# A change to a kernel

A Trainium2 kernel in Tile. Each change is traced through the code before it is run; then its result is given, and at the end why.

## The inputs

From the reference program:

~~~python
D_MODEL = 1024
BATCH = 1
SEQ = 1024
DEPTH = 2
HEAD_DIM = 64
A_WIDTH = D_MODEL // 2
A_HEADS = A_WIDTH // HEAD_DIM
CHUNK = 128
B_WIDTH = D_MODEL // 2
CONV_WIDTH = 31
IN_WIDTH = 2 * A_WIDTH + 2 * B_WIDTH
ATTN_HEADS = D_MODEL // HEAD_DIM
DILATED_PATTERNS = ((128, 1), (512, 4), (2048, 16))
BLOCK = 128
ROPE_THETA = 10000.0
D_FF = 2816
FFN_CONV_WIDTH = 3
EPS = 1e-6
NEG = -1e30
kernel_name = 'hybrid_gmlp_conformer_dilated_attn_block'
_drawn_inputs = setup_inputs
def setup_inputs(seed: int = 0) -> dict:
    key = jax.random.key(seed)
    keys = iter(jax.random.split(key, 32))
    n_even = (DEPTH + 1) // 2
    n_odd = DEPTH // 2
    f32 = jnp.float32
    def nrm(shape, scale):
        return jax.random.normal(next(keys), shape, f32) * scale
    def gain(shape):
        return 1.0 + nrm(shape, 0.02)
    return {
        'x': nrm((BATCH, SEQ, D_MODEL), 1.0),
        'even_norm_g': gain((n_even, D_MODEL)),
        'even_w_in': nrm((n_even, D_MODEL, IN_WIDTH), D_MODEL ** -0.5),
        'even_b_in': nrm((n_even, IN_WIDTH), 0.02),
        'even_v_ln_g': gain((n_even, A_WIDTH)),
        'even_v_ln_b': nrm((n_even, A_WIDTH), 0.02),
        'even_w_s': nrm((n_even, A_HEADS, CHUNK, CHUNK), CHUNK ** -0.5),
        'even_b_s': gain((n_even, A_HEADS, CHUNK)),
        'even_conv_w': nrm((n_even, CONV_WIDTH, B_WIDTH), CONV_WIDTH ** -0.5),
        'even_conv_b': nrm((n_even, B_WIDTH), 0.02),
        'even_conv_ln_g': gain((n_even, B_WIDTH)),
        'even_conv_ln_b': nrm((n_even, B_WIDTH), 0.02),
        'even_w_out': nrm((n_even, A_WIDTH + B_WIDTH, D_MODEL), (A_WIDTH + B_WIDTH) ** -0.5),
        'odd_norm_g': gain((n_odd, D_MODEL)),
        'odd_w_qkv': nrm((n_odd, D_MODEL, 3 * D_MODEL), D_MODEL ** -0.5),
        'odd_w_o': nrm((n_odd, D_MODEL, D_MODEL), D_MODEL ** -0.5),
        'ffn_norm_g': gain((DEPTH, D_MODEL)),
        'ffn_w_up': nrm((DEPTH, D_MODEL, 2 * D_FF), D_MODEL ** -0.5),
        'ffn_conv_w': nrm((DEPTH, FFN_CONV_WIDTH, 2 * D_FF), FFN_CONV_WIDTH ** -0.5),
        'ffn_conv_b': nrm((DEPTH, 2 * D_FF), 0.02),
        'ffn_w_down': nrm((DEPTH, D_FF, D_MODEL), D_FF ** -0.5),
        'final_norm_g': gain((D_MODEL,)),
    }
def setup_inputs(seed=0):
    import zlib
    import numpy as np
    out = dict(_drawn_inputs(seed))
    spreads = {}
    factors = {'even_norm_g': 3.247,
     'even_b_in': 3.333,
     'even_v_ln_g': 8.0,
     'even_v_ln_b': 8.0,
     'even_b_s': 6.438,
     'even_conv_b': 3.103,
     'even_conv_ln_g': 5.223,
     'even_conv_ln_b': 6.072,
     'odd_norm_g': 8.0,
     'ffn_norm_g': 3.229,
     'ffn_conv_b': 3.214,
     'final_norm_g': 2.74}
    for name, (base, spread) in spreads.items():
        noise = np.random.default_rng([zlib.crc32(name.encode()), seed]).standard_normal(out[name].shape)
        drawn = base * np.exp(spread * noise) if base else spread * noise
        out[name] = jnp.asarray(drawn.astype(out[name].dtype))
    for name, factor in factors.items():
        out[name] = (out[name] * factor).astype(out[name].dtype)
    return out
~~~

## The kernel

This version passes the check below. Parts that the changes do not touch are left out, as marked.

~~~python
from collections import deque
from contextlib import ExitStack
import numpy as np
import concourse.bass as bass
import concourse.tile as tile
from concourse import mybir
from concourse.masks import make_identity
from concourse._compat import with_exitstack
F32 = mybir.dt.float32
F32R = mybir.dt.float32r
AF = mybir.ActivationFunctionType
ALU = mybir.AluOpType
P = 128
D = 1024
S = 1024
NT = S // P
KT = D // P
HALF = 512
DEPTH = 2
AW = 512
NC4 = AW // P
A_HEADS = 8
CONV_W = 31
HD = 64
D_FF = 2816
NPAIR = D_FF // P
EPS = 1e-6
NEG = -1e30
O_LOW = 3
O_LOW_LAST = 16
O_LAND = 4
X_O_AT = 19
# ... lines 33 to 39 stand in the diff
YB_AT = 3
T_SLACK = 5.0
DMA_STEPS = 8
NORM_POOL = 6
N_EXTRA = 4
N_EXTRA2 = 2
NORM_MORE = {"ffn0": (0,) * NT, "attn": (0, 0, 0, -1, 0, 1, 2, 2), "ffn1": (2,) * 7 + (4,)}
V_LAG = 9
# ... lines 48 to 57 stand in the diff
U_AHEAD = 16
U_NEXT = 2
V_SLACK = 2.5
LAST_RATE = 0.6
H_TILES = 14
S_TILES = 23
NKP = NPAIR // 2
D_TAIL = 6
RAMP_AT = 56
W_SUMS_FROM = 4
W_SUMS_UP = 9
W_SUMS_AT = 20
START_AT = 8
N_PLAIN = 2
ROTATE = (1, 6, 7, 8, 9, 10)
ROTATE_FIRST = (1, 4, 3, 5, 6, 7)
class Ticker:
# ... lines 75 to 78 left out
    def after(self, n, fn, late=0):
        self.due.setdefault(self.t + n, []).append((late, len(self.due), fn))
    def tick(self, n=1):
        for _ in range(n):
            self.t += 1
            for _, _, fn in sorted(self.due.pop(self.t, []), key=lambda e: e[0]):
                fn()
            for h in self.hooks:
                h()
    def until(self, cond):
        guard = 0
        while not cond():
            self.tick()
            guard += 1
            assert guard < 10000
    def drain(self):
        while self.due:
            self.tick()
# ... lines 97 to 113 left out
def block_kernel(ctx, tc, io, out):
    nc = tc.nc
    ctx.enter_context(tc.manual_schedule())
    tk = Ticker()
    vec = Meter(nc.vector, 0.10, 1.06e-3)
    pool = Meter(nc.gpsimd, 0.12, 2.25e-3)
    tk.hooks.append(lambda: (vec.step(1.34), pool.step(1.3)))
    after, tick = tk.after, tk.tick
    cpool = ctx.enter_context(tc.tile_pool(name="cpool", bufs=1))
# ... lines 123 to 133 left out
    def stile(shape=(P, D), dt=F32, name="s"):
        return spool.tile(list(shape), dt, tag="s", name=nm(name))
    def bank(name="ps"):
        return pspool.tile([P, HALF], F32, tag="ps", name=nm(name))
# ... lines 138 to 145 left out
    ident = cpool.tile([P, P], F32, tag="ident", name="ident")
    make_identity(nc, ident)
    mhalf = cpool.tile([P, 4], F32, tag="mhalf", name="mhalf")
    nc.gpsimd.memset(mhalf, -0.5)
    def param(key, shape, l=None):
        t = cpool.tile(list(shape), F32, tag=key, name=nm(key))
        nc.sync.dma_start(t, io[key] if l is None else io[key][l])
# ... lines 153 to 155 left out
    def hi_of(hi, src):
        nc.scalar.copy(hi, src)
    def lo_of(lo, src, hi, eng=None):
        (eng or vec).tensor_tensor(lo, src, f32v(hi), op=ALU.subtract)
    def split(src, hi, lo, eng=None):
        hi_of(hi, src)
        lo_of(lo, src, hi, eng)
    class Weights:
        def __init__(self, groups):
# ... lines 165 to 168 left out
            self.raws = deque()
            self.parts = deque()
            self.lo_eng = None
            self.lo_at = 1
# ... lines 173 to 176 left out
                self.nf += 1
                self.raws.append(raw)
        def split_next(self, now=False):
            if not self.raws:
                self.fetch()
            if not self.raws:
                return
            raw = self.raws.popleft()
            hi, lo = hpair([P, D], "w")
            hi_of(hi, raw)
            def low():
                lo_of(lo, raw, hi, self.lo_eng)
                self.fetch()
            if now:
                low()
            else:
                after(self.lo_at, low)
            self.parts.append((hi, lo))
        def take(self, spread, delay=0):
            n = self.sizes[self.gi]
            self.gi += 1
            while len(self.parts) < n:
                self.split_next(True)
            ws = [self.parts.popleft() for _ in range(n)]
            if self.gi < len(self.sizes):
                left = self.sizes[self.gi] - len(self.parts)
                for i in range(left):
                    after(1 + delay + i * spread, self.split_next)
            return ws
    def mm3(out_ap, st, mv, first, last):
        nc.tensor.matmul(out_ap, st[0], mv[0], start=first, stop=False)
        nc.tensor.matmul(out_ap, st[0], mv[1], start=False, stop=False)
        nc.tensor.matmul(out_ap, st[1], mv[0], start=False, stop=last)
    def col(i):
        return slice(i, i + 1)
    def inv_sqrt_seed(sm, v, y0):
        pool.tensor_tensor(sm[:, y0], sm[:, v], mhalf[:, :v.stop - v.start], op=ALU.pow)
    def inv_sqrt_newton(sm, v, y0, t, y):
        if t.stop - t.start == 1:
            vec.scalar_tensor_tensor(sm[:, t], sm[:, v], sm[:, y0], sm[:, y0],
                                     op0=ALU.mult, op1=ALU.mult)
        else:
            vec.tensor_tensor(sm[:, t], sm[:, v], sm[:, y0], op=ALU.mult)
            vec.tensor_tensor(sm[:, t], sm[:, t], sm[:, y0], op=ALU.mult)
        vec.tensor_scalar(sm[:, t], sm[:, t], -0.5, 1.5, op0=ALU.mult, op1=ALU.add)
        vec.tensor_tensor(sm[:, y], sm[:, y0], sm[:, t], op=ALU.mult)
# ... lines 223 to 229 left out
    def operand(name):
        return tuple(htile([P, 4, HALF], name=name + z) for z in "hl")
    class Normed:
# ... lines 233 to 240 left out
        def at(self, t):
            def pick(k, cs=slice(0, HALF)):
                hi, lo = self.block(t, k // 4)
                return hi[:, k % 4, cs], lo[:, k % 4, cs]
            return pick
        def wait(self, t):
            tk.until(lambda: self.done[t] == 4)
            return self.at(t)
        def wait_tile(self, i):
            tk.until(lambda: self.done[i // 4] > i % 4)
            return self.at(i // 4)
    def rms_start(x_t):
# ... lines 253 to 255 left out
        def mean():
            vec.tensor_scalar(sm[:, 1:2], sm[:, 0:1], 1.0 / D, EPS,
                              op0=ALU.mult, op1=ALU.add)
# ... lines 259 to 262 left out
    def rms_scale(xn, sm, x_t, gb, on_pool):
        if on_pool:
            nc.scalar.activation(xn, x_t, AF.Copy, scale=sm[:, 4:5])
# ... lines 266 to 269 left out
    def norm_tile(i, x_t, gb, hT, on_pool, more=0, at=None):
# ... lines 271 to 274 left out
        def scale():
            rms_scale(st["xn"], st["sm"], x_t, gb, on_pool)
        def c():
            st["root"]()
            scale()
        def d():
            st["ps"] = []
            for b in range(2):
                ps = bank("psn")
                for k in range(4):
                    ks = slice((4 * b + k) * P, (4 * b + k + 1) * P)
                    nc.tensor.transpose(ps[:, k * P:(k + 1) * P], st["xn"][:, ks], ident)
                st["ps"].append(ps)
        def e():
            c0 = (i % 4) * P
            src = st["ps"]
            if hT.raw is not None:
                hT.raw[i] = r = stile([P, 2, HALF], name="xr")
                for b, ps in enumerate(src):
                    nc.scalar.copy(r[:, b, :], ps)
                src = [r[:, b, :] for b in range(2)]
            for b, ps in enumerate(src):
                hh, hl = hT.block(i // 4, b)
                v = ps.rearrange("p (k t) -> p k t", k=4)
                split(v, hh[:, :, c0:c0 + P], hl[:, :, c0:c0 + P])
            hT.done[i // 4] += 1
        if at is not None:
            for (n, late), fn in zip(at, (a, lambda: st["mean"](), lambda: st["root"](), scale, d, e)):
# ... lines 303 to 309 left out
    def by_quarters(hT, ws, outs, begin, done):
        for q in range(4):
# ... lines 312 to 314 left out
            cs = slice(q % 2 * 256, q % 2 * 256 + 256)
            for n, (wh, wl) in enumerate(ws):
                whv = wh.rearrange("p (k c) -> p k c", k=KT)
                wlv = wl.rearrange("p (k c) -> p k c", k=KT)
                if q % 2 == 0:
                    outs[(n, t)] = bank("psu")
                for k in range(KT):
                    mm3(outs[(n, t)][:, cs], (whv[:, k, :], wlv[:, k, :]),
                        x(k, cs), k == 0, k == KT - 1)
                    if k % 4 == 3:
                        yield
            if q % 2:
                for n in range(len(ws)):
                    after(1, lambda n=n, t=t: done(n, t))
    def up_units(hT, ws, outs, done=None):
        for t in range(2):
            x = hT.wait(t)
            for n, (wh, wl) in enumerate(ws):
                whv = wh.rearrange("p (k c) -> p k c", k=KT)
                wlv = wl.rearrange("p (k c) -> p k c", k=KT)
                ps = bank("psu")
                outs[(n, t)] = ps
                for k in range(KT):
                    mm3(ps, (whv[:, k, :], wlv[:, k, :]), x(k), k == 0, k == KT - 1)
                    if k == KT - 1 and done is not None:
                        after(1, lambda n=n, t=t: done(n, t))
                    if k % 2 == 1:
                        yield
# ... lines 343 to 366 stand in the diff
        return (lambda i: hi[:, i * P:(i + 1) * P], lambda i: lo[:, i * P:(i + 1) * P])
    def mix(x_src, hT, then, late, begin):
        accs, conv_todo = [], deque()
        dma_todo, dma_last = {}, {}
# ... lines 371 to 415 stand in the diff
            taps = list(range(CONV_W - 2, -1, -1))
# ... lines 417 to 426 stand in the diff
                start = len(dma_todo[c]) == n - 1
                if start:
                    pool.memset(t[:, :s], 0.0)
                    nc.scalar.activation(t[:, s:], h[:, :S - s], AF.Copy,
                                         scale=cw[:, c, j:j + 1])
                else:
                    nc.scalar.activation(t, h, AF.Copy, scale=cw[:, c, j:j + 1])
                def add():
                    if start:
                        nc.gpsimd.dma_start(sides[c], t)
                    else:
                        nc.gpsimd.dma_start(sides[c][:, s:], t[:, :S - s], accum_op=ALU.add)
                    if not dma_todo[c]:
                        after(CLOSE_AT, close)
                after(1, add)
            def close():
                t = stile(name="side")
                nc.sync.dma_start(t, sides[c])
                def merge():
                    pool.tensor_tensor(acc, t, acc, op=ALU.add)
                    left[0] -= 1
                after(MERGE_STEPS, merge)
            def dve_tap(j):
                s = CONV_W - 1 - j
                vec.scalar_tensor_tensor(
                    acc[:, s:], h[:, :S - s], cw[:, c, j:j + 1], acc[:, s:],
                    op0=ALU.mult, op1=ALU.add)
            left[0] += n > 0
            dma_todo[c] = deque(lambda j=j: dma_tap(j) for j in taps[:n])
            dma_last[c] = tk.t
            conv_todo.append(deque(lambda j=j: dve_tap(j) for j in taps[n:]))
        def background():
            ready = [c for c in dma_todo if dma_todo[c] and tk.t >= dma_last[c] + DMA_STEPS]
            if ready and tk.t >= max(dma_last.values()) + DMA_PACE:
                c = min(ready, key=lambda c: (dma_last[c], c))
                dma_last[c] = tk.t
                dma_todo[c].popleft()()
            while conv_todo and vec.backlog < slack[0]:
                turn[0] = not turn[0] and len(conv_todo) > 1
                todo = conv_todo[turn[0]]
                todo.popleft()()
                if not todo:
                    conv_todo.remove(todo)
        tk.hooks.append(background)
        for c in range(NC4):
            outs, st = {}, {}
            def done(n, t, c=c, outs=outs, st=st):
                if n != 1:
                    return
                sl = slice(t * HALF, (t + 1) * HALF)
                if t == 0:
                    st["sig"], st["h"] = stile(name="sig"), stile(name="h")
                nc.scalar.activation(st["sig"][:, sl], outs[(1, t)], AF.Sigmoid,
                                     bias=b_in[:, 12 + c:13 + c])
                vec.scalar_tensor_tensor(
                    st["h"][:, sl], outs[(0, t)], b_in[:, 8 + c:9 + c], st["sig"][:, sl],
                    op0=ALU.add, op1=ALU.mult)
                if t == 1:
                    queue_conv(c, st["h"])
            ws = weights.take(3, 0 if c else W_DELAY)
            drive(up_units(hT, ws, outs, done) if c else
                  by_quarters(hT, ws, outs, begin, done))
# ... lines 489 to 493 left out
        vhs = [(stile([P, NT, P], F32R, name="vh"), stile([P, NT, P], F32R, name="vl"))
               for _ in range(NC4)]
        v_pair = {}
        def v_chain(i, ps):
# ... lines 498 to 503 left out
            def a():
                vec.tensor_tensor(z, ps, vbi[:, 0, :], op=ALU.add)
# ... lines 506 to 509 left out
            def inv():
                var = sm[:, 12:16].rearrange("p (q e) -> p q e", e=2)[:, :, 1]
                vec.tensor_scalar_add(sm[:, 16:18], var, EPS)
                inv_sqrt_seed(sm, slice(16, 18), slice(18, 20))
            def root():
                inv_sqrt_newton(sm, slice(16, 18), slice(18, 20), slice(20, 22), slice(22, 24))
            def c(e):
# ... lines 517 to 519 left out
                vec.scalar_tensor_tensor(y, y, sm[:, 22 + e:23 + e], vgb[:, 1, :],
                                         op0=ALU.mult, op1=ALU.add)
            def d(e):
                for p4 in range(NC4):
                    hi_of(vhs[p4][0][:, i - 1 + e, :], zs[:, e, p4 * P:(p4 + 1) * P])
            def d2(e):
                for p4 in range(NC4):
                    lo_of(vhs[p4][1][:, i - 1 + e, :], zs[:, e, p4 * P:(p4 + 1) * P],
# ... lines 528 to 537 left out
        ws = weights.take(3)
        weights.lo_at = 2
        after(U_AHEAD, weights.split_next)
        slack[0] = V_SLACK
        for i in range(NT):
            x = hT.wait(i // 4)
            cs = slice((i % 4) * P, (i % 4 + 1) * P)
            ps = bank("psv")
            for k in range(KT):
                wh, wl = ws[k // 2]
                sl = slice((k % 2) * AW, (k % 2 + 1) * AW)
                mm3(ps, x(k, cs), (wh[:, sl], wl[:, sl]), k == 0, k == KT - 1)
                if k % 2 == 1:
                    if k == KT - 1:
                        v_chain(i, ps)
                    tick()
# ... lines 554 to 559 left out
        wsh, wsl = hpair([P, A_HEADS, P], "ws")
        after(4, lambda: hi_of(wsh, wsT_r))
        after(7, lambda: lo_of(wsl, wsT_r, wsh))
        us = {}
        yas = {}
        def mix_pair(c):
            st = {}
            def a():
                vh, vl = vhs[c]
                st["ps"] = []
                for e in range(2):
                    hh = 2 * c + e
                    ps = bank("psm")
                    ch = slice(e * HD, (e + 1) * HD)
                    mm3(ps, (wsh[:, hh, :], wsl[:, hh, :]), (vh[:, :, ch], vl[:, :, ch]),
                        True, True)
                    st["ps"].append(ps)
            def b():
                st["mixed"] = mixed = stile([P, NT, P], name="mixed")
                for e in range(2):
                    hh = 2 * c + e
                    nc.scalar.activation(
                        mixed[:, :, e * HD:(e + 1) * HD],
                        st["ps"][e].rearrange("p (c d) -> p c d", d=HD),
                        AF.Identity, bias=bs[:, hh:hh + 1])
            def d():
                st["pt"] = []
                for t in range(2):
                    pt = bank("pst")
                    for i in range(4):
                        nc.tensor.transpose(pt[:, i * P:(i + 1) * P],
                                            st["mixed"][:, 4 * t + i, :], ident)
                    st["pt"].append(pt)
            def e():
                u = us[c]
                for t in range(2):
                    sl = slice(t * HALF, (t + 1) * HALF)
                    vec.tensor_tensor(u[:, sl], st["pt"][t], u[:, sl], op=ALU.mult)
                yh, yl = hpair([P, S], "ya")
                hi_of(yh, u)
                after(1, lambda: lo_of(yl, u, yh))
                yas[c] = tok_view(yh, yl)
            for n, fn in enumerate((a, b, None, d)):
                if fn:
                    after(MIX_AT + MIX_STEPS * c + n, fn)
# ... lines 605 to 612 stand in the diff
                xb.append(htile([P, 2, D], F32, "x"))
            xs.append(xb[i // 2][:, i % 2, :] if i < 4 else stile(name="x"))
            nc.scalar.dma_start(xs[i], x_src[i * P:(i + 1) * P, :])
        for c in range(NC4):
            outs = {}
            def done(n, t, c=c, outs=outs):
                if t == 0:
                    us[c] = stile(name="u")
                sl = slice(t * HALF, (t + 1) * HALF)
                nc.scalar.activation(us[c][:, sl], outs[(0, t)], AF.Gelu_apprx_tanh,
                                     bias=b_in[:, c:c + 1])
                if t == 1:
                    after(max(1, mixed_at + MIX_AT + MIX_STEPS * c + 4 - tk.t), ends[c])
            if c < NC4 - 1:
                ws = weights.take(2)
                after(U_NEXT, weights.split_next)
            else:
                ws = weights.take(W_OUT_STEPS, W_OUT_DELAY)
                load_x(0)
            drive(up_units(hT, ws, outs, done))
        slack[0] = T_SLACK
        ybs = {}
        def yb_chain(t):
            yns = [None] * 4
            sm = smpool.tile([P, 48], F32, tag="sm4", name=nm("sm4"), bufs=1)
            st = {"ps": []}
            def turn(q):
                i = 4 * t + q
                ps = bank("psc")
                for c in range(NC4):
                    nc.tensor.transpose(ps[:, c * P:(c + 1) * P],
                                        accs[c][:, i * P:(i + 1) * P], ident)
                st["ps"].append(ps)
            def stats(q):
                vec.bn_stats(sm[:, 6 * q:6 * q + 6], st["ps"][q])
                vec.bn_aggr(sm[:, 24 + 2 * q:26 + 2 * q], sm[:, 6 * q:6 * q + 6])
            def inv():
                var = sm[:, 24:32].rearrange("p (q e) -> p q e", e=2)[:, :, 1]
                vec.tensor_scalar_add(sm[:, 32:36], var, EPS)
                inv_sqrt_seed(sm, slice(32, 36), slice(36, 40))
            def root():
                inv_sqrt_newton(sm, slice(32, 36), slice(36, 40), slice(40, 44), slice(44, 48))
# ... lines 655 to 657 left out
            def rows(q):
# ... lines 659 to 661 left out
                nc.scalar.activation(yn, st["ps"][q], AF.Identity,
                                     bias=sm[:, 32 + q:33 + q], scale=sm[:, 44 + q:45 + q])
            def back(cp):
                yb = stile([P, 2, HALF], name="yb")
                pbs = []
                for e in range(2):
                    c = 2 * cp + e
                    pb = bank("psb")
                    for q in range(4):
                        nc.tensor.transpose(pb[:, q * P:(q + 1) * P],
                                            yns[q][:, c * P:(c + 1) * P], ident)
                    pbs.append(pb)
                def act():
                    for e in range(2):
                        c = 2 * cp + e
                        nc.scalar.activation(yb[:, e, :], pbs[e], AF.Silu,
                                             bias=clnb[:, c:c + 1], scale=clng[:, c:c + 1])
                def spl():
                    yh = stile([P, 2, HALF], F32R, name="ybh")
                    yl = stile([P, 2, HALF], F32R, name="ybl")
                    split(yb, yh, yl)
# ... lines 683 to 685 left out
            for q in range(4):
                after(1 + q // 2, lambda q=q: turn(q))
                after(2 + q // 2, lambda q=q: stats(q), 1)
            after(4, inv)
            after(5, root)
            for q in range(4):
                after(6 + q // 2, lambda q=q: rows(q))
            after(8 + 2 * t, lambda: back(0))
            after(9 + 2 * t, lambda: back(1))
        def conv_finished():
            return not left[0] and not conv_todo
        started = []
        def yb_hook():
            if not started and conv_finished():
                started.append(tk.t)
# ... lines 701 to 711 stand in the diff
                    :, c % 2, (i % 4) * P:(i % 4 + 1) * P]
            return pick(0), pick(1)
        late()
        weights.lo_at = 1
        ws, f = weights.take(4), then(xs)
        for t in range(2):
            tk.until(lambda: all((t, cp) in ybs for cp in range(2)))
            drive(down_units([yb_view(k) for k in range(NC4)], ws, xs, f,
                             tiles=range(4 * t, 4 * t + 4)))
        tk.hooks.remove(background)
        tk.hooks.remove(yb_hook)
    class DownOperands:
        A = {"a11": 0, "a12": 1, "a22": 2, "s2": 3, "s3": 4, "s4": 5, "s1": 6}
        B = {"t1": 0, "t3": 1, "t4": 2, "t2": 3}
        def __init__(self, l):
            self.a = dpool.tile([NKP, 7, P, HALF], F32, tag=f"act{l}", name=f"act{l}")
            self.t = dpool.tile([NKP, 4, P, HALF], F32, tag=f"wt{l}", name=f"wt{l}")
            self.w = io["w_down"][l]
            self.rows, self.raw = {}, {}
        def put(self, j, y):
            n = j // 2
            if j % 2 == 0:
                self.rows[n] = y
                nc.sync.dma_start(self.a[n, 0], y[:, 0:HALF])
                return
            a1, a2 = (t.rearrange("p (z c) -> p z c", z=2) for t in (self.rows.pop(n), y))
            self.store(self.a, n, 1, a2)
            def sums():
                pool.tensor_tensor(a2[:, 1, :], a1[:, 1, :], a2[:, 1, :], op=ALU.add)
# ... lines 741 to 747 left out
        def w_fetch(self, n):
            self.raw[n] = [stile([P, 2, HALF], name="wq") for _ in range(2)]
# ... lines 750 to 753 left out
        def w_sums(self, n):
            b1, b2 = self.raw.pop(n)
# ... lines 756 to 760 left out
        def load(self, a, b, n):
            t = stile([P, 2, HALF], name="ab")
            nc.sync.dma_start(t[:, 0, :], self.a[n, self.A[a]])
            if b in self.B:
                src = self.t[n, self.B[b]]
            else:
                k, h = 2 * n + int(b[1]) - 1, int(b[2]) - 1
                src = self.w[k * P:(k + 1) * P, h * HALF:(h + 1) * HALF]
            nc.sync.dma_start(t[:, 1, :], src)
            return t
    def ffn_up(l, acts):
# ... lines 772 to 775 left out
        def fetch(j):
            if j < NPAIR:
                raws[j] = (stile(name="wr"), stile(name="wr"))
                for n in range(2):
                    src = io["w_up"][l, j + n * NPAIR].rearrange("p k c -> p (k c)")
                    nc.sync.dma_start(raws[j][n], src)
        def base(y, c, m, sl):
            nc.scalar.activation(y[:, sl], c, AF.Identity, bias=fcb[:, m:m + 1],
                                 scale=fcw[:, m, 2:3])
        def taps(y, c, before, m, sl):
            for tap in (1, 0):
                s = 2 - tap
                w = fcw[:, m, tap:tap + 1]
                o = sl.start
                if before is not None:
                    vec.scalar_tensor_tensor(
                        y[:, o:o + s], before[:, HALF - s:], w, y[:, o:o + s],
                        op0=ALU.mult, op1=ALU.add)
                vec.scalar_tensor_tensor(
                    y[:, o + s:o + HALF], c[:, :HALF - s], w, y[:, o + s:o + HALF],
                    op0=ALU.mult, op1=ALU.add)
        halves = (slice(0, HALF), slice(HALF, S))
        class Conv:
            def __init__(self, j):
                self.j, self.y, self.c, self.n = j, {}, {}, 0
            def put(self, n, t, c):
# ... lines 802 to 806 left out
                taps(self.y[n], c, self.c.get((n, 0)) if t else None, m, halves[t])
# ... lines 808 to 812 left out
            def gate(self):
                vec.tensor_tensor(self.y[1], self.y[0], self.y[1], op=ALU.mult)
                after(1, lambda: acts.put(self.j, self.y[1]))
        def view(part):
            return part.rearrange("p (k c) -> p k c", k=4)
        def first_part(j):
            hi, lo = stile(dt=F32R, name="wh"), stile(dt=F32R, name="wl")
            raw = raws[j][len(first[j])]
            hi_of(hi, raw)
            after(1, lambda: lo_of(lo, raw, hi))
# ... lines 823 to 828 left out
        def plain(j, hT):
            tk.until(lambda: len(first[j]) == 2)
# ... lines 831 to 833 left out
        def split_s(src, shape=(P, 2, HALF)):
            hi, lo = stile(shape, F32R, name="wh"), stile(shape, F32R, name="wl")
            hi_of(hi, src)
            after(1, lambda: lo_of(lo, src, hi))
            return hi, lo
        def plan(j, lead, early=0):
# ... lines 840 to 847 left out
            def sums():
                g, v = two(raws[j][0]), two(raws[j][1])
                s12, s4 = stile([P, 2, HALF], name="s12"), stile([P, 2, HALF], name="s4")
                o["s12r"], o["s4r"] = s12, s4
                pool.tensor_tensor(s12[:, 0, :], v[:, 0, :], v[:, 1, :], op=ALU.add)
# ... lines 853 to 859 left out
            def s4_parts():
                hl = stile([P, 2, HALF], F32R, name="w4")
                hi_of(hl[:, 0, :], o["s4r"][:, 0, :])
                after(1, lambda: lo_of(hl[:, 1, :], o["s4r"][:, 0, :], hl[:, 0, :]))
                o["s4"] = hl
# ... lines 865 to 869 left out
        def product(ps, a, b, first, last, ks=(0, 1, 2, 3)):
            (ah, al), (bh, bl) = a, b
            ah, al = view(ah), view(al)
            for k in ks:
                st, mv = (ah[:, k, :], al[:, k, :]), (bh[:, k, :], bl[:, k, :])
                f, e = first and k == 0, last and k == 3
                nc.tensor.matmul(ps, st[0], mv[0], start=f, stop=False, skip_group_check=True)
                nc.tensor.matmul(ps, st[0], mv[1], start=False, stop=False,
                                 skip_group_check=True)
                nc.tensor.matmul(ps, st[1], mv[0], start=False, stop=e, skip_group_check=True)
                if k % 2 == 1:
                    tick()
        T, sums = {}, {}
        tails = deque()
# ... lines 884 to 890 left out
        def t_parts(i, m):
# ... lines 892 to 894 left out
            c = slice(i * P, (i + 1) * P)
            v = sums[i][m].rearrange("p (k t) -> p k t", k=4)
            split(v, hi[:, :, c], lo[:, :, c], pool if m == 4 else None)
        class Pair:
            def __init__(self, j, hT):
                self.j, self.hT, self.o, self.cv, self.sn = j, hT, prep[j], Conv(j), {}
            def part(self, key, e):
                return self.o[key][0][:, e, :], self.o[key][1][:, e, :]
            def snap(self, key):
                self.sn[key] = stile([P, HALF], name="sn")
                nc.scalar.copy(self.sn[key], self.b)
            def p12(self):
                self.b, self.a = bank("psb"), bank("psa")
                product(self.b, self.part("a1", 0), self.hT.block(0, 0), True, True)
                after(1, lambda: self.snap("p1"))
                product(self.a, self.part("a1", 1), self.hT.block(0, 1), True, True)
                def c11():
                    vec.tensor_tensor(self.a, self.a, self.sn["p1"], op=ALU.add)
                    after(1, lambda: self.cv.put(0, 0, self.a))
                after(1, c11)
            def p6(self):
                product(self.b, self.part("s12", 1), T[2], False, True)
                after(1, lambda: self.snap("u2"))
            def p57(self):
                self.c = bank("psc")
                end = self.j == NPAIR - 1
                product(self.c, self.part("s12", 0), T[1], True, True,
                        (0, 1) if end else (0, 1, 2, 3))
                product(self.b, self.part("s3", 0), T[3], False, True)
                after(1, lambda: self.snap("u3"))
                if end:
                    product(self.c, self.part("s12", 0), T[1], False, True, (2, 3))
                def c22():
                    self.e = bank("pse")
                    vec.tensor_tensor(self.e, self.c, self.sn["u3"], op=ALU.add)
                    self.sn["e"] = self.e
                after(1 if end else 2, c22)
            def p4(self):
                tk.until(lambda: "u3" in self.sn)
                product(self.b, self.part("s3", 1), T[4], False, True)
                after(1, lambda: self.cv.put(1, 0, self.b))
                after(2, lambda: self.cv.put(1, 1, self.e))
            def p3(self):
                tk.until(lambda: "e" in self.sn and "s4" in self.o)
                hl = self.o["s4"]
                product(self.c, (hl[:, 0, :], hl[:, 1, :]), self.hT.block(1, 1), False, True)
                def c12():
                    vec.tensor_tensor(self.c, self.c, self.sn["u2"], op=ALU.add)
                    after(2, lambda: self.cv.put(0, 1, self.c), 1)
                after(1, c12)
        def run(hT):
            tk.until(lambda: 1 in raws)
# ... lines 947 to 954 left out
            tk.hooks.append(as_they_come)
            for j in range(N_PLAIN):
                gens.append(plain(j, hT))
                for _ in range(8):
                    next(gens[j])
                    tick()
            hT.wait(1)
            as_they_come()
            tk.hooks.remove(as_they_come)
            for n, m in enumerate((2, 1, 3, 4)):
# ... lines 965 to 970 left out
            for j in range(N_PLAIN, NPAIR):
                plan(j + 1, 14)
                after(4, lambda j=j: fetch(j + 2))
                if j >= W_SUMS_FROM and j % 2 == 0:
                    n = (j - W_SUMS_FROM) // 2
                    acts.w_fetch(n)
                    after(W_SUMS_AT, lambda n=n: acts.w_sums(n))
# ... lines 978 to 986 left out
    def ffn_down(l, acts, x_src, tails, then, late):
        ops, raws = {}, {}
        xs = {}
        banks = {}
# ... lines 991 to 995 left out
        todo_f, todo_p = deque(steps), deque(steps)
        def part(q, n):
            raw = raws.pop((q, n)).rearrange("p z c -> p (z c)")
            if (q, n) in steps[-2:]:
                hi, lo = stile(dt=F32R, name="abh"), stile(dt=F32R, name="abl")
            else:
                hi, lo = hpair([P, D], "ab")
            hi_of(hi, raw)
            after(1, lambda: lo_of(lo, raw, hi))
            ops[(q, n)] = (hi, lo)
        def ahead(n_f, n_p, done):
            while todo_f and len(steps) - len(todo_f) < done + n_f:
                q, n = todo_f.popleft()
                raws[(q, n)] = acts.load(*prods[q][:2], n)
            while todo_p and len(steps) - len(todo_p) < done + n_p:
                part(*todo_p.popleft())
        def load_x(i):
            xs[i] = stile(name="x")
            nc.sync.dma_start(xs[i], x_src[i * P:(i + 1) * P, :])
        def last_sums(z):
            acts.w_fetch(z)
            after(8, lambda: acts.w_sums(z))
# ... lines 1018 to 1020 left out
        def one(q, n, i, ps, first, last):
            hi, lo = ops[(q, n)]
            c = slice(i * P, (i + 1) * P)
            for k, (a, b) in enumerate(((hi, hi), (hi, lo), (lo, hi))):
                nc.tensor.matmul(ps, a[:, c], b[:, HALF:D], start=first and k == 0,
                                 stop=last and k == 2, skip_group_check=True)
        def add(i, ps, blocks):
            for p, h in blocks:
                x = xs[4 * p + i][:, h * HALF:(h + 1) * HALF]
                vec.tensor_tensor(x, ps, x, op=ALU.add)
        f = then(xs)
# ... lines 1032 to 1037 left out
        for q, (_, _, name, new, blocks) in enumerate(prods):
            if new:
                banks[name] = [bank("psd") for _ in range(4)]
# ... lines 1041 to 1045 left out
            for m, (n, i) in enumerate(order):
                if n > seen:
# ... lines 1048 to 1057 left out
                    tk.until(lambda: (q, n) in ops)
                ps = banks[name][i]
                one(q, n, i, ps, new and n == 0, n == NKP - 1)
                if m % 2 == 1:
                    tick()
                if n == NKP - 1:
                    after(1, lambda i=i, ps=ps, to=blocks: add(i, ps, to))
# ... lines 1065 to 1070 left out
        return xs
    def attention(x_dram, hT, then, late):
        o_dram = dpool.tile([KT, 2, P, S], F32, tag="o_dram", name="o_dram")
        l_dram = dpool.tile([KT, 16, P], F32, tag="l_dram", name="l_dram")
# ... lines 1075 to 1079 left out
        big = deque()
# ... lines 1081 to 1083 left out
        tk.hooks.append(big_step)
        def project(raws, fins):
            ws = weights.take(4)
            outs = {}
            def done(n, t):
                nc.scalar.copy(raws[n]()[:, t * HALF:(t + 1) * HALF], outs[(n, t)])
                if t == 1:
                    fins[n]()
            yield from up_units(hT, ws, outs, done)
# ... lines 1093 to 1099 left out
        def rotate(raw, fin_h, fin_l, at, put):
# ... lines 1101 to 1111 left out
            def add():
                vec.tensor_tensor(raw(), raw(), st["sw"], op=ALU.add)
                after(at[4] - at[3], hi, 1)
            def hi():
                st["rh"] = stile(dt=F32R, name="rh")
                hi_of(st["rh"], raw())
                after(1, lambda: fin_h(st["rh"]), 1)
                after(at[5] - at[4], lambda: put(lo), -1)
            def lo():
                st["rl"] = stile(dt=F32R, name="rl")
                lo_of(st["rl"], raw(), st["rh"])
                after(1, lambda: fin_l(st["rl"]))
            after(at[0], swap)
            for n, fn in zip(at[1:4], (m2, m1, add)):
                after(n, lambda fn=fn: put(fn))
        def stack(t, z, src, e):
            nc.sync.dma_start(f32v(t[z * HD:(z + 1) * HD, :]), f32v(src[e * HD:(e + 1) * HD, :]))
        def prepare(hp):
# ... lines 1130 to 1172 left out
            at = ROTATE if hp else ROTATE_FIRST
            put = big.append if hp == 1 else (lambda fn: fn())
            fins = [lambda: rotate(rk, k_hi, k_lo, at, put),
                    lambda: rotate(rq, q_hi, q_lo, at, put)]
            if hp:
                weights.lo_eng = pool
            if hp:
                yield from project([rk], fins[:1])
                yield from project([rq], fins[1:])
            def fin_v():
                v2 = [stile([P, NT, P], F32R, name="v2") for _ in range(2)]
                def half(t):
                    pv = bank("pv")
                    for i in range(4):
                        c = (4 * t + i) * P
                        nc.tensor.transpose(pv[:, i * P:(i + 1) * P], rv()[:, c:c + P], ident)
                    def ev():
                        pvv = pv.rearrange("p (t c) -> p t c", c=P)
                        for e in range(2):
                            o = v2[e][:, 4 * t:4 * t + 4, :]
                            split(pvv[:, :, e * HD:(e + 1) * HD], o[:, :, 0:HD], o[:, :, HD:P])
# ... lines 1194 to 1198 left out
            if hp:
                yield from project([rv], [fin_v])
            else:
                yield from project([rk, rq, rv], [*fins, fin_v])
        lsum = {}
        def scores(hp, e, qi, p):
# ... lines 1205 to 1211 left out
            cut = n - 256 if HALF < n < HALF + 256 else HALF
            for a, w in ((0, min(n, cut)), (cut, n - cut)):
                if w <= 0:
                    continue
                ws = max(w, 256)
                ps = bank("pss")
                nc.tensor.matmul(ps[:, :ws], q, kh[:, a:a + ws], start=True, stop=False)
                nc.tensor.matmul(ps[:, :ws], q, kl[:, a:a + ws], start=False, stop=True)
                pss.append((a, w, ps))
            def top():
                for a, w, ps in pss:
                    vec.tensor_tensor_reduce(
                        out=p[:, a:a + w], in0=ps[:, :w],
                        in1=mask[:, S - n + a:S - n + a + w],
                        op0=ALU.add, op1=ALU.max, scale=1.0,
                        scalar=NEG if a == 0 else sm[:, 0:1],
                        accum_out=sm[:, 0:1] if a == 0 else sm[:, 1:2])
                m = sm[:, 0:1] if n <= HALF else sm[:, 1:2]
                vec.tensor_scalar_mul(sm[:, 2:3], m, -0.125)
            def ex():
                c = e * 8 + qi
                nc.scalar.activation(p, p, AF.Exp, bias=sm[:, 2:3], scale=0.125,
# ... lines 1234 to 1307 left out
        def finish_pair(hp):
# ... lines 1309 to 1315 left out
                nc.tensor.transpose(st["ps"][0:16, 0:P], ls, ident)
# ... lines 1317 to 1320 left out
            def d():
                st["r"] = r = stile(name="r")
                for e in range(2):
                    src = l_dram[hp, 8 * e:8 * e + 8, :].rearrange("a b -> (a b)")
# ... lines 1325 to 1349 left out
        xs = []
        def all_units():
# ... lines 1352 to 1367 left out
            while any(k not in o_acts for k in O_GROUPS[0]):
                yield "wait"
# ... lines 1370 to 1425 left out
    def rows(w, ks):
# ... lines 1427 to 1443 left out
    def norm_into(ph):
        gb = load_gain(gain_row[ph])
        hT = Normed(ph.startswith("ffn"))
        def then(xs):
            def f(i):
                norm_tile(i, xs[i], gb, hT, i < NORM_POOL, more=NORM_MORE[ph][i])
                nc.sync.dma_start(x_drams[ph][i * P:(i + 1) * P, :], xs[i])
            return f
        return hT, then
    def final(xs):
        gb = load_gain(4)
        st = {}
        def square(i, h):
# ... lines 1457 to 1460 left out
            sl = slice(h * HALF, (h + 1) * HALF)
# ... lines 1462 to 1466 left out
        def f(i):
# ... lines 1468 to 1473 left out
            def fin(t):
                sl = slice(t * HALF, (t + 1) * HALF)
# ... lines 1476 to 1485 left out
    weights = Weights(mix_groups())
    hT = Normed()
    xs = []
# ... lines 1489 to 1497 left out
    cw = param("cw", [P, NC4, CONV_W])
# ... lines 1499 to 1503 left out
        norm_tile(i, xs[i], gb, hT, False, at=at)
# ... lines 1505 to 1515 left out
    weights.lo_eng = None
    class Next:
        def __init__(self, ph):
            self.ph = ph
        def then(self, xs):
            self.hT, mk = norm_into(self.ph)
            return mk(xs)
    up = {}
    acts = {}
    def ffn_start(l):
        acts[l] = DownOperands(l)
        up[l] = ffn_up(l, acts[l])
        up[l][0]()
    def attn_start():
        nonlocal weights
        weights = Weights(attn_groups())
# ... lines 1532 to 1543 left out
    tk.drain()
# ... lines 1545 to 1591 left out
def kernel(**inputs):
# ... lines 1593 to 1598 left out
    for name, a in named.items():
        a = np.ascontiguousarray(a)
        arrays[f"in_{name}_dram"] = a
        io[name] = nc.dram_tensor(f"in_{name}_dram", a.shape, mybir.dt.from_np(a.dtype),
# ... lines 1603 to 1608 left out
~~~

## The check

Each version is built for the chip and then run in the instruction-level simulator with its race detector on. The run must end, and the outputs must be finite and agree with the reference within bounds. A version can fail by a data race, a semaphore race, a deadlock, NaN or inf, wrong values, a read of memory that it has not written, or a refusal by the build. The simulator fills memory that was never written with NaN and refuses most reads of bytes that still belong to an earlier tile. Tile gives a tile its slot at its first write; tiles of one tag take their slots in the order in which the code first writes them, while other ready work may be reordered; a deadlock over slots is found when the kernel is built.

## Change 1, to the kernel above

~~~diff
--- before.py
+++ after.py
@@ -33,7 +33,6 @@
 X_O_PACE = 4
 O_GROUPS = ((0, 1, 2), (3, 4), (5, 6, 7))
 DMA_TAPS = (6, 10, 9, 7)
-PE_TAPS = 4
 DMA_PACE = 3
 CLOSE_AT = 6
 MERGE_STEPS = 6
@@ -48,10 +47,10 @@
 V_LOW = 2
 MIX_AT = 17
 MIX_STEPS = 4
-DIAG_AT = 20
 W_OUT_STEPS = 3
 W_OUT_DELAY = 4
 W_OUT2_STEPS = 5
+YA_HEAD = 4
 X_AHEAD = 3
 W_DELAY = 6
 W_O_DELAY = 12
@@ -343,24 +342,42 @@
     def drive(gen):
         for _ in gen:
             tick()
-    def down_units(acts, ws, xs, then=None, to=None, tiles=range(NT)):
+    def down_units(acts, ws, xs, then=None, to=None, tiles=range(NT), head=0):
         to = to or xs
         n = len(ws)
-        for i in tiles:
-            for t in range(2):
-                sl = slice(t * HALF, (t + 1) * HALF)
-                ps = bank("psd")
-                for j in range(n):
-                    ah, al = acts[j]
-                    mm3(ps, (ah(i), al(i)), (ws[j][0][:, sl], ws[j][1][:, sl]),
-                        j == 0, j == n - 1)
-                    if j % 2 == 1 and j < n - 1:
-                        yield
-                after(1, lambda i=i, sl=sl, ps=ps: vec.tensor_tensor(
-                    to[i][:, sl], ps, xs[i][:, sl], op=ALU.add))
+        units = [(i, t) for i in tiles for t in range(2)]
+        banks = {}
+        def part(u, js):
+            i, t = u
+            sl = slice(t * HALF, (t + 1) * HALF)
+            for j in js:
+                ah, al = acts[j]
+                a = ah(i), al(i)
+                if j == 0:
+                    banks[u] = bank("psd")
+                mm3(banks[u], a, (ws[j][0][:, sl], ws[j][1][:, sl]), j == 0, j == n - 1)
+                if j % 2 == 1 and j < n - 1:
+                    yield
+        def close(u):
+            i, t = u
+            sl = slice(t * HALF, (t + 1) * HALF)
+            ps = banks.pop(u)
+            after(1, lambda: vec.tensor_tensor(to[i][:, sl], ps, xs[i][:, sl], op=ALU.add))
+        for u in units[:head]:
+            yield from part(u, range(n - 1))
+            if n % 2 == 0:
                 yield
-            if then is not None:
-                after(1, lambda i=i: then(i))
+        for m, u in enumerate(units[:head]):
+            yield from part(u, (n - 1,))
+            close(u)
+            if m % 2 == 1:
+                yield
+        for u in units[head:]:
+            yield from part(u, range(n))
+            close(u)
+            yield
+            if then is not None and u[1] == 1:
+                after(1, lambda i=u[0]: then(i))
     def down_group(*args, **kw):
         drive(down_units(*args, **kw))
     def tok_view(hi, lo):
@@ -371,45 +388,6 @@
         left, turn = [0], [False]
         slack = [2.0]
         sides = dpool.tile([NC4, P, S], F32, tag="sides", name="sides")
-        pe = {}
-        def diagonals():
-            pe["d"] = []
-            for m0 in range(0, PE_TAPS, KT):
-                n = min(KT, PE_TAPS - m0)
-                d = stile([P, n, P], name="dg")
-                for m in range(n):
-                    j = CONV_W - 3 - 2 * (m0 + m)
-                    nc.scalar.activation(d[:, m, :], ident, AF.Copy,
-                                         scale=cw[:, NC4 - 1, j:j + 1])
-                dh, dl = (stile([P, n, P], F32R, name="dg" + z) for z in "hl")
-                after(3, lambda d=d, dh=dh, dl=dl: split(d, dh, dl))
-                pe["d"] += [(dh[:, m, :], dl[:, m, :]) for m in range(n)]
-        def pe_operands():
-            pe["h"] = stile(dt=F32R, name="hh"), stile(dt=F32R, name="hl")
-            hi_of(pe["h"][0], pe["src"])
-            after(1, lambda: lo_of(pe["h"][1], pe["src"], pe["h"][0]))
-        def pe_taps():
-            hh, hl = pe["h"]
-            for t in range(2):
-                ps = bank("psk")
-                for m in range(PE_TAPS):
-                    s = 2 * (m + 1)
-                    o = 0 if t else s
-                    rows = slice(t * HALF + o - s, (t + 1) * HALF - s)
-                    dh, dl = pe["d"][m]
-                    for n, (d, h) in enumerate(((dh, hh), (dh, hl), (dl, hh))):
-                        nc.tensor.matmul(ps[:, o:], d, h[:, rows],
-                                         start=m == 0 and n == 0,
-                                         stop=m == PE_TAPS - 1 and n == 2,
-                                         skip_group_check=True)
-                    if m % 2 == 1:
-                        tick()
-                def add(t=t, ps=ps):
-                    o = 0 if t else 2
-                    y = accs[-1][:, t * HALF + o:(t + 1) * HALF]
-                    vec.tensor_tensor(y, ps[:, o:], y, op=ALU.add)
-                    left[0] -= t
-                after(1, add)
         def queue_conv(c, h):
             acc = stile(name="acc")
             accs.append(acc)
@@ -417,10 +395,6 @@
             n = DMA_TAPS[c]
             nc.scalar.activation(acc, h, AF.Identity, bias=cb[:, c:c + 1],
                                  scale=cw[:, c, CONV_W - 1:CONV_W])
-            if c == NC4 - 1:
-                taps = [j for j in taps if j % 2 or j < CONV_W - 1 - 2 * PE_TAPS]
-                pe["src"] = h
-                left[0] += 1
             def dma_tap(j):
                 s = CONV_W - 1 - j
                 t = stile(name="tap")
@@ -605,8 +579,6 @@
             return e
         mixed_at = tk.t
         ends = [mix_pair(c) for c in range(NC4)]
-        after(DIAG_AT, diagonals)
-        after(DIAG_AT + 4, pe_operands)
         xb, xs = [], []
         def load_x(i):
             if i < 4 and i % 2 == 0:
@@ -701,11 +673,16 @@
                 for t in range(2):
                     after(YB_AT + 4 * t, lambda t=t: yb_chain(t))
         tk.hooks.append(yb_hook)
-        pe_taps()
-        tk.until(lambda: all(k in yas for k in range(NC4)))
         for i in range(1, NT):
             after(max(1, 4 * i - X_AHEAD), lambda i=i: load_x(i))
-        down_group([yas[k] for k in range(NC4)], weights.take(W_OUT2_STEPS), xs)
+        def ya_view(c):
+            def pick(part):
+                def view(i):
+                    tk.until(lambda: c in yas)
+                    return yas[c][part](i)
+                return view
+            return pick(0), pick(1)
+        down_group([ya_view(c) for c in range(NC4)], weights.take(W_OUT2_STEPS), xs, head=YA_HEAD)
         def yb_view(c):
             def pick(part):
                 return lambda i: ybs[(i // 4, c // 2)][part][
~~~

### Trace

1. The hunks in order.
 - `PE_TAPS` and `DIAG_AT` go; `YA_HEAD = 4` arrives.
 - `down_units` is rewritten around `part(u, js)` and `close(u)`, with `head` units opened early; it uses "psd" banks of tag "ps".
 - `diagonals`, `pe_operands` and `pe_taps` go (tag "s" tiles, "psk" banks), with the tap filter and the extra `left[0] += 1` in `queue_conv`.
 - Their two `after` calls go.
 - `pe_taps()` and the wait on all `yas` go; `ya_view(c)` waits lazily inside the operand lookup.

2. Does channel block 3 still get every tap once? `taps` is 29..0, thirty entries, and tap 30 is in the initial activation with `cw[:, c, CONV_W - 1:CONV_W]`. `DMA_TAPS[3]` is 7, so 29..23 go to `dma_tap` and 22..0, 23 entries, to `dve_tap`. Previously PE took j = 28, 26, 24, 22. The removed filter was what excluded them, so nothing is lost or doubled.

3. Can `conv_finished` still become true? `left[0] += n > 0` adds four in all and each `merge` subtracts one. The PE part's increment and its `left[0] -= t` left together. The `background` hook stays until the end, so the DVE queue empties. This closes.

4. `down_units` with `head=0`, as the `yb` call uses it. `units` is (i,0),(i,1) per tile. Each unit runs j = 0..n-1 with a yield at odd j below n-1, then `close`, then a yield; `then` is scheduled after the second unit's yield. That is the old sequence exactly. `banks[u]` is made at j == 0 before the first `mm3`.

5. With `head=4`, n = 4, the units are (0,0),(0,1),(1,0),(1,1). Pass one runs j = 0,1, yields, j = 2, yields: 2 ticks per unit, 8 in all. Pass two runs j = 3 for each, with `stop` on its third matmul, `close`, and a yield after units 1 and 3. Start is at j = 0 only. Each open group has its own bank, and the Trainium skill (PSUM page) limits a `first_mm` clear to the bank holding the output, so the four open partial sums survive.

6. Is a `ya` low half read before it is written? In `e`, `yas[c] = tok_view(yh, yl)` is set at once, while `after(1, lambda: lo_of(yl, u, yh))` comes a tick later. A lookup that left `tk.until` in exactly that tick would emit a matmul ahead of the write. So the ticks must be counted.

7. Let M be `mixed_at`. Each u block takes 2 × 4 = 8 ticks, so the loop ends at M+32. For c = 3 the last `done` runs at M+32, and `max(1, M+17+12+4-(M+32))` is 1: `e` at M+33, `yl` at M+34. Its transposes `d` are at M+17+12+3 = M+32. For c = 2, `done` is at M+24, so `e` is at M+29, `yl` at M+30. Blocks 0 and 1 are earlier.

8. First uses: unit 0 reads c = 0, 1 at M+32, c = 2 at M+33 and, after eight ticks, c = 3 at M+40. All low halves are already emitted, c = 3 six ticks before. Later units read later. The lazy wait never spins, and the suspicion closes on `units[:head]` taking 8 ticks.

9. Are there enough PSUM banks? The pool's `bufs` is left out; PSUM has 8 banks. Open "psd": 1 at M+32, 2 at M+34, 3 at M+36, 4 at M+38. At M+32 two "pst" for c = 3 exist, released by `e` at M+33. By M+38 only the four psd remain of these. The adds fall at M+41 and M+42.

10. Can `yb_chain` overlap this? Chain 0 holds 4 psc banks from two ticks after its start, and chain 1 adds two before `rows` of chain 0 release any: six. With four psd that would be ten. So when can conv finish, at tick F? Block 3 is queued about when its GLU units end, some 32 v ticks before M. Its seven DMA taps are at least `DMA_STEPS = 8` apart, the first 8 after queueing: last at no earlier than M-32+56 = M+24. Then 1, `CLOSE_AT` 6 and `MERGE_STEPS` 6 give F ≥ M+37. `DMA_PACE = 3` shared by 32 taps pushes it later.

11. Chain 0 starts at F+3 ≥ M+40, with first psc at M+41 and four at M+42. Chain 1's come at F+8 ≥ M+45. By M+42 the four head banks have had their adds emitted, and the remaining units hold one or two each, as in the old loop. Six psc and two psd make eight. The margin is small but the printed constants keep head and peak apart. Unprinted ticks between v and u enlarge M relative to the queueing and could narrow it.

12. Residual tiles: `load_x(i)` is at max(1, 4i-3). `load_x(1)` is emitted at M+33 and first added at M+41; `load_x(2)` at M+37, used after M+42; tile 7 at M+57, while its units begin about M+62. `xs[i]` exists in every case.

13. Slots of tag "s": the diagonal tiles (three) and `hh`, `hl` vanish, so pressure drops, though block 3's `h` lives until its last DVE tap. The `w` pairs: `weights.take(W_OUT2_STEPS)` now runs at M+32, and its first `split_next` at M+33 is registered after `e`, so `ya[3]` is first written before it. u weights and the `hT` blocks had their last read before M+32. The later splits keep their spacing relative to the matmuls. Nothing is added to either pool.

14. `tk.until` inside a generator: `drive` ticks only between yields, so a nested tick cannot re-enter the generator.

15. Weighing. Arithmetic and tap coverage are intact, and no certain fault appeared. The riskiest new access is the c = 3 low half in `part(u, (n - 1,))`, closed by the eight head ticks against `after(1, lambda: lo_of(yl, u, yh))` at M+34. The remaining doubt is a slot deadlock if the conv ended early enough to meet four open banks. The forecast is that the check is passed.

Verdict before the run: it passes the check (chance of passing: 84 in 100).

### Result

The version read memory that it had not written, or went out of bounds.

~~~text
RuntimeError: Attempt to read data for sbuf tensor w_217_1776 (id: 160) accessed memory that's potentially conflicting with
  - hTl_31_166 (line 138, id: 34)
~~~

## Trying a fix

The message says that a read of weight tile `w_217_1776` touched bytes still belonging to `hTl_31_166`. `split_next` appends a pair to `parts` after `hi_of`, but `low` comes `lo_at` = 2 ticks later. With M as `mixed_at`, the take at M+24 likely finds one part and schedules three splits, at M+29, M+32 and M+35. Removing `pe_taps()` and the `yas` wait moves the next take to M+32. It pops the third pair, whose low half is due at M+34; unit 0 reads it at M+33. A repair must emit every pending low half before this take hands pairs out. Doing so inside `take` needs no assumed group count and shifts no matmul; other takes stay as they are. The printed `ya` and `yb` lookups show no such gap.

~~~diff
--- before.py
+++ after.py
@@ -170,4 +170,5 @@
             self.lo_eng = None
             self.lo_at = 1
+            self.lows = []
         def fetch(self):
             if self.nf < len(self.items):
@@ -185,6 +186,10 @@
             hi_of(hi, raw)
             def low():
+                if low not in self.lows:
+                    return
+                self.lows.remove(low)
                 lo_of(lo, raw, hi, self.lo_eng)
                 self.fetch()
+            self.lows.append(low)
             if now:
                 low()
@@ -192,5 +197,8 @@
                 after(self.lo_at, low)
             self.parts.append((hi, lo))
-        def take(self, spread, delay=0):
+        def take(self, spread, delay=0, whole=False):
+            if whole:
+                for low in list(self.lows):
+                    low()
             n = self.sizes[self.gi]
             self.gi += 1
@@ -683,5 +691,6 @@
                 return view
             return pick(0), pick(1)
-        down_group([ya_view(c) for c in range(NC4)], weights.take(W_OUT2_STEPS), xs, head=YA_HEAD)
+        down_group([ya_view(c) for c in range(NC4)], weights.take(W_OUT2_STEPS, whole=True), xs,
+                   head=YA_HEAD)
         def yb_view(c):
             def pick(part):
~~~

Every pair popped by this take has both halves written before the first head matmul; the later scheduled call finds its `low` gone and does nothing, so no half or fetch is repeated. One fetch moves up by at most two ticks. The leftover split at M+35 still runs early, but four `ya`, eight `w` and two `xb` tiles make fourteen, the value of `H_TILES`. A hidden slot or bank deadlock is the main doubt. Chance of passing: 73 in 100.

The patched version passed the check.

The run confirms that completing pending low halves inside the take removes the refused read; it was not run on a chip. The patch cures the fault and keeps the head units and lazy lookups. "A repair must emit every pending low half before this take hands pairs out" is too strict: each low half need only come before its first read in code order, and the flush is one way to secure that. The left-over part count rests on group sizes that are left out, and the count of fourteen slots rests on the left-out lines of `hpair` and `htile`. The lines that fill `ybs` are left out too, so the printed code does not settle the `yb` lookups. Takes without `whole=True` still rely on spacing.

## Why change 1 failed

The deciding rule is that a read must follow its write in code order; it comes from the code and the message. Before the change, the four ticks of `pe_taps()` protected these operands: the take came at M+36, the third pair had its low half at M+34, and the fourth pair, split at M+35, had its low half at M+37. Both were read at M+37, after those writes. This count takes one left-over part at M+24. A chip would be harmed: the matmul is issued ahead of the write and multiplies leftover bytes (not run).

The trace in hindsight. Step 13 went wrong. It noted that `weights.take(W_OUT2_STEPS)` moved to M+32, then stated "The later splits keep their spacing relative to the matmuls", looking only at splits scheduled after that take. The earlier splits from `W_OUT_STEPS = 3`, `W_OUT_DELAY = 4` stay tied to M+24, while the matmuls moved four ticks nearer.

Step 6 asked exactly this question, but only of `ya`; step 8 answered it for the activations and not for the `ws[j]` operand beside them in the same `mm3`. Step 15 therefore named the wrong riskiest access. Step 1 listed the removal of `pe_taps()` without counting its four ticks as a delay that protected a later read.

Step 13 also called the split at M+33 the take's first, but `split_next(True)` likely already runs inside the take at M+32, before `ya[3]` is written. Step 12 is off by one tick, without harm: units 2 and 3 close at M+41, so `xs[1]` is first added at M+42, not M+41. The bank doubt of steps 10 and 11 was not what failed, and the patched version passed without touching it.

To carry over. When a change moves a consumer relative to its producers in a tick-scheduled kernel, as by removing ticks before it, recount every operand's delayed write, the weights' low halves included, against the new tick of its first read.
